# A change to a kernel

A Trainium2 kernel in Tile. Each change is traced through the code before it is run; then its result is given, and at the end why.

## The inputs

From the reference program:

~~~python
D_MODEL = 1024
BATCH = 1
SEQ = 512
DEPTH = 2
HEAD_DIM = 64
SB_HEADS = 8
SB_WIDTH = SB_HEADS * HEAD_DIM
NSA_HEADS = 8
NSA_KV_HEADS = 2
NSA_GROUP = NSA_HEADS // NSA_KV_HEADS
NSA_WIDTH = NSA_HEADS * HEAD_DIM
NSA_KV_WIDTH = NSA_KV_HEADS * HEAD_DIM
NSA_BRANCHES = 3
CMP_LEN = 32
CMP_STRIDE = 16
CMP_HIDDEN = 256
SEL_BLOCK = 64
SEL_TOP_N = 8
WINDOW = 512
Q_BLOCK = 128
ROPE_THETA = 10000.0
NORM_EPS = 1e-6
FORCED_BONUS = 1e4
NEG_INF = -1e30
IN_SPLITS = (SB_WIDTH, SB_WIDTH, SB_WIDTH, SB_WIDTH,
             NSA_WIDTH,
             NSA_KV_WIDTH, NSA_KV_WIDTH,
             NSA_KV_WIDTH, NSA_KV_WIDTH,
             NSA_KV_WIDTH, NSA_KV_WIDTH,
             NSA_BRANCHES * NSA_HEADS,
             NSA_WIDTH,
             D_MODEL, D_MODEL)
N_IN = 4 * SB_WIDTH + NSA_WIDTH + 6 * NSA_KV_WIDTH + NSA_BRANCHES * NSA_HEADS + NSA_WIDTH + 2 * D_MODEL
kernel_name = 'hybrid_stickbreak_nsa_block'
_drawn_inputs = setup_inputs
def setup_inputs(seed: int = 0) -> dict:
    key = jax.random.key(seed)
    ks = jax.random.split(key, 14)
    f32 = jnp.float32
    x = jax.random.normal(ks[0], (BATCH, SEQ, D_MODEL), f32)
    offsets = jax.random.randint(ks[1], (BATCH, 1), 0, SEQ, dtype=jnp.int32)
    positions = (jnp.arange(SEQ, dtype=jnp.int32)[None, :] + offsets).astype(jnp.int32)
    norm_g = 1.0 + 0.02 * jax.random.normal(ks[2], (DEPTH, D_MODEL), f32)
    w_in = jax.random.normal(ks[3], (DEPTH, D_MODEL, N_IN), f32) * D_MODEL ** -0.5
    q_norm_g = 1.0 + 0.02 * jax.random.normal(ks[4], (DEPTH, HEAD_DIM), f32)
    k_norm_g = 1.0 + 0.02 * jax.random.normal(ks[5], (DEPTH, NSA_BRANCHES, HEAD_DIM), f32)
    cmp_pe = 0.1 * jax.random.normal(ks[6], (DEPTH, 2, CMP_LEN, HEAD_DIM), f32)
    cmp_w1 = jax.random.normal(ks[7], (DEPTH, 2, CMP_LEN * HEAD_DIM, CMP_HIDDEN), f32) * (CMP_LEN * HEAD_DIM) ** -0.5
    cmp_b1 = 0.01 * jax.random.normal(ks[8], (DEPTH, 2, CMP_HIDDEN), f32)
    cmp_w2 = jax.random.normal(ks[9], (DEPTH, 2, CMP_HIDDEN, HEAD_DIM), f32) * CMP_HIDDEN ** -0.5
    w_up_a = jax.random.normal(ks[10], (DEPTH, SB_WIDTH, D_MODEL), f32) * SB_WIDTH ** -0.5
    w_up_b = jax.random.normal(ks[11], (DEPTH, NSA_WIDTH, D_MODEL), f32) * NSA_WIDTH ** -0.5
    w_out = jax.random.normal(ks[12], (DEPTH, D_MODEL, D_MODEL), f32) * D_MODEL ** -0.5
    return {'x': x, 'positions': positions, 'norm_g': norm_g, 'w_in': w_in,
            'q_norm_g': q_norm_g, 'k_norm_g': k_norm_g, 'cmp_pe': cmp_pe,
            'cmp_w1': cmp_w1, 'cmp_b1': cmp_b1, 'cmp_w2': cmp_w2,
            'w_up_a': w_up_a, 'w_up_b': w_up_b, 'w_out': w_out}
def setup_inputs(seed=0):
    import zlib
    import numpy as np
    out = dict(_drawn_inputs(seed))
    spreads = {}
    factors = {'norm_g': 5.504, 'q_norm_g': 8.0, 'k_norm_g': 8.0, 'cmp_pe': 4.383, 'cmp_b1': 8.0}
    for name, (base, spread) in spreads.items():
        noise = np.random.default_rng([zlib.crc32(name.encode()), seed]).standard_normal(out[name].shape)
        drawn = base * np.exp(spread * noise) if base else spread * noise
        out[name] = __import__('jax').numpy.asarray(drawn.astype(out[name].dtype))
    for name, factor in factors.items():
        out[name] = (out[name] * factor).astype(out[name].dtype)
    return out
~~~

## The kernel

This version passes the check below. Parts that the changes do not touch are left out, as marked.

~~~python
import heapq
import math
from collections import deque
from contextlib import ExitStack
import numpy as np
import concourse.bass as bass
import concourse.tile as tile
from concourse import mybir
from concourse._compat import with_exitstack
from concourse.masks import make_identity
F32 = mybir.dt.float32
F32R = mybir.dt.float32r
BF16 = mybir.dt.bfloat16
I32 = mybir.dt.int32
AF = mybir.ActivationFunctionType
ALU = mybir.AluOpType
AX = mybir.AxisListType
PSUM = bass.MemoryType.PSUM
P = 128
S = 512
D = 1024
KD = D // P
NT = S // P
DEPTH = 2
NIN = 5912
HD = 64
C_SQ, C_SK, C_SV, C_SZ, C_NQ = 0, 512, 1024, 1536, 2048
C_KC, C_VC, C_KS, C_VS, C_KW, C_VW = 2560, 2688, 2816, 2944, 3072, 3200
C_NG, C_NZ, C_GA, C_GB = 3328, 3352, 3864, 4888
NCMP = 31
EPS = 1e-6
NEG = -1e30
VN = 280
PRIO = 300
FIRST_R = 6
N_WARM = (3, 2, 2, 3)
# ... lines 37 to 43 stand in the diff
N_GATE = 13
@with_exitstack
def kernel_body(
    ctx: ExitStack,
    tc: tile.TileContext,
    x: bass.AP,
    positions: bass.AP,
    norm_g: bass.AP,
    w_in: bass.AP,
    q_norm_g: bass.AP,
    k_norm_g: bass.AP,
    cmp_pe: bass.AP,
    cmp_w1: bass.AP,
    cmp_b1: bass.AP,
    cmp_w2: bass.AP,
    w_up_a: bass.AP,
    w_up_b: bass.AP,
    w_out: bass.AP,
    consts_in: bass.AP,
    out: bass.AP,
    depth: int = DEPTH,
):
    nc = tc.nc
    V, A, T, G = nc.vector, nc.scalar, nc.tensor, nc.gpsimd
    ctx.enter_context(tc.manual_schedule(engines={mybir.EngineType.PE}))
    cp = ctx.enter_context(tc.tile_pool(name="cp", bufs=1))
    hp = ctx.enter_context(tc.tile_pool(name="hp", bufs=KD))
    wraw = ctx.enter_context(tc.tile_pool(name="wraw", bufs=4))
    wsp = ctx.enter_context(tc.tile_pool(name="wsp", bufs=3))
    zp = ctx.enter_context(tc.tile_pool(name="zp", bufs=1))
    gp = ctx.enter_context(tc.tile_pool(name="gp", bufs=1))
    wk = ctx.enter_context(tc.tile_pool(name="wk", bufs=6))
    ps = ctx.enter_context(tc.tile_pool(name="ps", bufs=1, space=PSUM))
    dram = ctx.enter_context(tc.tile_pool(name="dr", bufs=1, space=bass.MemoryType.DRAM))
    def bank(tag, bufs):
        return ps.tile([P, 512], F32, tag=tag, name=tag, bufs=bufs)
    def acc_bank():
        return bank("acc", 2)
    def s_bank():
        return bank("S", 4)
# ... lines 84 to 108 left out
    xs = [dram.tile([KD, P, S], F32, name=f"xs{l}") for l in range(depth)]
    r_bc = cp.tile([P, S], F32, name="r_bc")
    r_col = cp.tile([P, NT], F32, name="r_col")
    cols = cp.tile([P, 32], F32, name="cols")
    with tc.high_priority(offset=3000):
# ... lines 114 to 118 left out
    def order(ins, before):
        tc.add_manual_dep(ins.ins, before.ins.name,
                          mybir.DependencyInfo(mybir.DependencyClass.NoSync, mybir.DependencyReason.DATA),
                          reason="table order")
    def load_table(name, after=()):
# ... lines 124 to 127 left out
    def load_exp_ln(after=()):
        return load_table("natural_log_exp_and_others", after)
    lns, exps, sigs = deque(maxlen=10), deque(maxlen=10), deque(maxlen=2)
    def act_ln(dst, src, **kw):
        lns.append(act_exp(dst, src, AF.Ln, **kw))
    def sigmoid_exp_ln(dst, src):
        A.activation(dst, src, AF.Abs)
        A.activation(dst, dst, AF.Exp, scale=-1.0)
        act_ln(dst, dst, bias=1.0)
        V.scalar_tensor_tensor(dst, src, 0.0, dst, op0=ALU.min, op1=ALU.subtract)
        A.activation(dst, dst, AF.Exp)
    def copy_pool(dst, src):
        G.tensor_scalar(dst, src, 1.0, 0.0, op0=ALU.mult, op1=ALU.add)
# ... lines 141 to 144 left out
    nones = cp.tile([P, P], F32R, name="nones")
    V.tensor_scalar(nones, onesf, -1.0, None, op0=ALU.mult)
    scr = wk.tile([P, P], F32, tag="wk", name="scr")
    G.affine_select(scr, onesf, pattern=[[-1, P]], compare_op=ALU.is_ge, fill=0.0, base=0, channel_multiplier=1)
    ntri = cp.tile([P, P], F32R, name="ntri")
    V.tensor_scalar(ntri, scr, -1.0, None, op0=ALU.mult)
    zero = wk.tile([P, P], F32, tag="wk", name="zero")
    V.memset(zero, 0.0)
    mk_sb = cp.tile([P, P], F32, name="mk_sb")
    V.memset(mk_sb, -NEG)
    G.affine_select(mk_sb, mk_sb, pattern=[[1, P]], compare_op=ALU.is_gt, fill=NEG, base=0, channel_multiplier=-1)
    mk_n = cp.tile([P, 2, P], BF16, name="mk_n")
    mtmp2 = wk.tile([P, P], F32, tag="wk", name="mtmp2")
    G.affine_select(mtmp2, zero, pattern=[[-1, P]], compare_op=ALU.is_ge, fill=NEG, base=0, channel_multiplier=1)
# ... lines 159 to 162 left out
    for i in range(NT):
        G.affine_select(mk_c[:, i], mk_c[:, i], pattern=[[-16, 32]], compare_op=ALU.is_ge, fill=NEG,
# ... lines 165 to 168 left out
    G.affine_select(valid, valid, pattern=[[P, NT]], compare_op=ALU.is_ge, fill=0.0, base=-31, channel_multiplier=1)
# ... lines 170 to 176 left out
        V.tensor_scalar(kt, kt, MAGIC, None, op0=ALU.subtract)
# ... lines 178 to 180 left out
    cos_t = cp.tile([P, S], F32, name="cos_t")
    sin_t = cp.tile([P, S], F32, name="sin_t")
# ... lines 183 to 190 left out
    def act_exp(dst, src, func, **kw):
        ins = A.activation(dst, src, func, **kw)
        if sin_tab.n > 0:
            sin_tab.n -= 1
            order(ins, sin_tab.load)
        return ins
    def angles_load():
        pos_i = wk.tile([P, S], I32, tag="wk", name="pos_i")
        nc.sync.dma_start(pos_i, positions[0:1, :].to_broadcast([P, S]))
        pc.later(LAT["ang"], lambda: angles_reduce(pos_i))
    def angles_reduce(pos_i):
# ... lines 202 to 206 left out
        V.tensor_reduce(mp1, sin_m, axis=AX.X, op=ALU.add)
# ... lines 208 to 210 left out
        pc.later(LAT["sin"], angles_sin)
# ... lines 212 to 222 left out
    def finish_r(hs):
        pr = t_bank()
        T.matmul(pr, onesf, hs.ssq, start=True, stop=True)
        y0 = wk.tile([P, S], F32, tag="wk", name="ry0")
        yy = wk.tile([P, S], F32, tag="wk", name="ryy")
        A.activation(y0, pr, AF.Ln, bias=eps_t, scale=1.0 / D)
        A.activation(y0, y0, AF.Exp, scale=-0.5)
        A.activation(yy, y0, AF.Square)
        vv = wk.tile([P, S], F32, tag="wk", name="rvv")
# ... lines 232 to 238 left out
        A.activation(hs.er, hs.er, AF.Exp, scale=-2.0, bias=lneps)
# ... lines 240 to 244 left out
    def split_x(hs, l, k, xk):
        hh = hp.tile([P, S], F32R, tag="hh", name="hh")
        hl = hp.tile([P, S], F32R, tag="hl", name="hl")
        gc = cols[:, l * KD + k:l * KD + k + 1]
        A.activation(hh, xk, AF.Copy, scale=gc)
        V.scalar_tensor_tensor(hl, xk, gc, hh.bitcast(F32), op0=ALU.mult, op1=ALU.subtract)
        hs.hh.append(hh)
        hs.hl.append(hl)
    def x_block(hs, l, k, xk):
        G.dma_start(xs[l][k], xk)
        sq = wk.tile([P, S], F32, tag="wk", name="xsq")
# ... lines 256 to 265 left out
    class Pacer:
        def __init__(self):
            self.now = 0.0
            self.seq = 0
            self.due = []
            self.fill = deque()
        def tick(self, us):
            self.now += us
        def later(self, us, fn):
            self.seq += 1
            heapq.heappush(self.due, (self.now + us, self.seq, fn))
        def run_due(self, force=False):
            while self.due and (force or self.due[0][0] <= self.now):
                heapq.heappop(self.due)[2]()
                force = False
        def step(self):
            self.run_due()
            if self.fill:
                if next(self.fill[0], "end") == "end":
                    self.fill.popleft()
# ... lines 286 to 290 left out
        def pump(self, us):
            end = self.now + us
            while self.now < end and self.fill:
                self.step()
        def until(self, cond):
            while not cond():
                assert self.step()
# ... lines 298 to 300 left out
    pc = Pacer()
    def mm(out, lhsT, rhs, start, stop, us, **kw):
        T.matmul(out, lhsT, rhs, start=start, stop=stop, **kw)
        pc.tick(us)
    def tr(out, in_, ident):
        T.transpose(out, in_, ident)
        pc.tick(0.11)
    W = H()
    W.plan, W.raw, W.split, W.i, W.ahead, W.first = [], {}, {}, 0, 3, 3
    def w_load(i):
        key = W.plan[i]
        kind, l = key[0], key[1]
        raw = wraw.tile([P, 1120], F32, tag="raw", name="raw")
# ... lines 314 to 317 left out
        elif kind == "pair":
# ... lines 319 to 322 left out
        elif kind == "tok":
            pieces, half = key[2], key[3]
            n = sum(m for _, m in pieces)
# ... lines 326 to 330 left out
        elif kind == "w1":
# ... lines 332 to 334 left out
        elif kind == "up":
            ms = slice(key[2] * P, (key[2] + 1) * P)
# ... lines 337 to 344 left out
        W.raw[i] = rv
    eng = H()
    eng.copy = A.copy
    def w_split(i):
# ... lines 349 to 353 left out
        hi = wsp.tile([P, 1120], F32R, tag="hi", name="whi")[:, :n].rearrange("p (k c) -> p k c", k=rv.shape[1])
        lo = wsp.tile([P, 1120], F32R, tag="lo", name="wlo")[:, :n].rearrange("p (k c) -> p k c", k=rv.shape[1])
        with tc.high_priority(offset=3000 if i < W.first else PRIO):
            for ins in (eng.copy(hi, rv), V.tensor_sub(lo, rv, hi.bitcast(F32))):
                if i < W.first:
                    tc.keep_in_program_order(ins)
# ... lines 360 to 373 left out
    def gemm_k(po, wh, wl, ah, al):
        n = len(ah)
        for k in range(n):
            mm(po, wh[:, k], ah[k], k == 0, False, 0.216)
            mm(po, wl[:, k], ah[k], False, False, 0.216)
            mm(po, wh[:, k], al[k], False, k == n - 1, 0.216)
    def gemm(po, wh, wl, ah, al):
        n = len(ah)
        for k in range(n):
            mm(po, wh[:, k], ah[k], k == 0, False, 0.216)
            yield
            mm(po, wh[:, k], al[k], False, False, 0.216)
            yield
        for k in range(n):
            mm(po, wl[:, k], ah[k], False, k == n - 1, 0.216)
# ... lines 389 to 394 left out
    def proj_tok(l, pieces, evac):
        n = sum(m for _, m in pieces)
        h0 = w_get("tok", l, pieces, 0)
        h1 = w_get("tok", l, pieces, 1)
        for i in range(NT):
            po = acc_bank()
            sl = slice(i * P, (i + 1) * P)
            for k in range(KD):
                wh, wl = (h0, h1)[k // 4]
                hh, hl = hs.hh[k][:, sl], hs.hl[k][:, sl]
                mm(po[:, :n], hh, wh[:, k % 4], k == 0, False, 0.113)
                mm(po[:, :n], hh, wl[:, k % 4], False, False, 0.113)
                mm(po[:, :n], hl, wh[:, k % 4], False, k == KD - 1, 0.113)
                yield
            evac(i, po)
    def wkt(name):
        return wk.tile([P, S], F32, tag="wk", name=name)
    def norm_rope(po, gcol, done):
        xq = wkt("xq")
        sq = wkt("sq")
        with tc.high_priority(offset=PRIO_EV):
            A.activation(sq, po, AF.Square)
            A.activation(xq, po, AF.Copy)
        def rest():
            pm = t_bank()
            mm(pm, blk, sq, True, True, 0.86)
            y0 = wkt("y0")
# ... lines 422 to 425 left out
            yy = wkt("yy")
# ... lines 427 to 437 left out
            G.tensor_mul(qc, xq, cos_t)
            V.tensor_mul(rot, rot, sin_t)
            V.tensor_add(rot, qc, rot)
            done(rot)
        pc.later(LAT["norm"], rest)
    def stack_q(X, q):
        for g in range(2):
            a, b = slice(g * HD, (g + 1) * HD), slice((1 - g) * HD, (2 - g) * HD)
            A.activation(X[a, g], q[a], AF.Copy)
# ... lines 447 to 453 left out
    X_FILL = [('q', 0), ('sq', 1), ('sk', 1), ('sq', 2), ('sk', 2), ('cmp', 0), ('vs', 1), ('mlp', 0), ('sq', 3), ('mlp', 1),
# ... lines 455 to 457 left out
    G_TAGS = [("gv", 4), ("sph0", 2), ("spl0", 2), ("e", 2), ("w", 2), ("sK2", 2), ("gx", 2)]
    def gate_col(a):
        return (C_GA, C_GB)[a % 2] + a // 2 * P
    def g_tile(tag, dt=F32, n=S):
        return gp.tile([P, n], dt, tag=tag, name=tag, bufs=dict(G_TAGS)[tag])
    def fill_plan(l, kind, a):
        if kind == "vs":
# ... lines 465 to 494 left out
    def first_sq(i):
        with tc.high_priority(offset=3000):
            xv = x_sb[i].rearrange("p (h s) -> p h s", h=2)
            keep(A.activation(g_tile("gx"), xv[:, 0], AF.Square, accum_out=ssc[:, 0, 2 * i:2 * i + 1]))
            keep(V.scalar_tensor_tensor(g_tile("gx"), xv[:, 1], 1.0, xv[:, 1], op0=ALU.mult, op1=ALU.mult,
                                        accum_out=ssc[:, 0, 2 * i + 1:2 * i + 2]))
    def first_tr(ks):
        pos = [s_bank() for _ in ks]
        for i in range(NT):
            if len(ks) > 1:
                for _ in range(N_WARM[i]):
                    T.matmul(warm[:, :P], onesf, onesf, start=True, stop=True)
            for po, k in zip(pos, ks):
# ... lines 508 to 510 left out
    def first_x(k, po):
        xk = g_tile(("e", "w", "sph0", "spl0")[k % 4])
        hh = hp.tile([P, S], F32R, tag="hh", name="hh")
        hl = hp.tile([P, S], F32R, tag="hl", name="hl")
        gc = cols[:, k:k + 1]
        with tc.high_priority(offset=3000):
            keep(A.copy(xk, po))
            G.tensor_scalar(hh, xk, gc, 0.0, op0=ALU.mult, op1=ALU.add)
            keep(V.scalar_tensor_tensor(hl, xk, gc, hh.bitcast(F32), op0=ALU.mult, op1=ALU.subtract))
        first_xk.append(xk)
        hs.hh.append(hh)
        hs.hl.append(hl)
    def first_r():
# ... lines 524 to 528 left out
        A.activation(y0, y0, AF.Exp, scale=-0.5)
# ... lines 530 to 534 left out
        for i in range(NT):
            dg = wk.tile([P, P], F32, tag="wk", name="dg")
            V.tensor_scalar(dg, identf, r_col[:, i:i + 1], None, op0=ALU.mult)
            dgs.append(dg)
        return dgs
    def first_r_bc(dgs):
        po = t_bank()
        for i in range(NT):
            mm(po[:, i * P:(i + 1) * P], onesf, dgs[i], True, True, 0.214)
        A.copy(r_bc, po)
        eps_over_r2(hs)
    def first_pe():
# ... lines 547 to 559 left out
        pc.later(8.0, first_pe_t)
    for l in range(depth):
        yt = [zp.tile([P, 2, S], F32, tag="y0", name="y")] + [None] * 3
        hs.er = yt[0][:, 1]
        last = l == depth - 1
        with ExitStack() as lc:
            at = lc.enter_context(tc.tile_pool(name=f"at{l}", bufs=1, reuse_waits="tile"))
            sb_in, n_in, n_q = {}, {}, {}
            w_last = deque(maxlen=2)
            done = set()
# ... lines 570 to 577 left out
            def prep_vs(c):
                def evac_s(i, po):
                    with tc.high_priority(offset=PRIO_EV):
                        V.tensor_scalar(vS[i][:, c * 256:(c + 1) * 256], po[:, :256], r_col[:, i:i + 1], None,
                                        op0=ALU.mult)
                yield from proj_tok(l, VS_P[c], evac_s)
                done.add(("vs", c))
            def prep_vn():
                def evac_n(i, po):
                    with tc.high_priority(offset=PRIO_EV):
                        A.activation(vN[:, i], po[:, :VN], AF.Copy, scale=r_col[:, i:i + 1])
# ... lines 589 to 592 left out
                done.add("vn")
            def prep_cmp():
                for f in f_v:
                    V.memset(f[:, :, :, :, NCMP:], 0.0)
                for a, c in ((0, C_KC), (1, C_VC)):
                    po = yield from proj(l, "col", c)
                    ct = wkt("ct")
                    with tc.high_priority(offset=PRIO_EV):
                        V.tensor_mul(ct, po, r_bc)
                    for g in range(2):
                        gs = slice(g * HD, (g + 1) * HD)
                        pe_v = pe_t[gs, l, a].rearrange("p (k t) -> p k t", t=2)
                        src = ct[gs].rearrange("p (c k t) -> p k t c", k=8, t=2)
                        def block(hf, a=a, g=g, src=src, pe_v=pe_v):
                            for t in range(2):
                                V.tensor_tensor(
                                    f_v[hf][t * HD:(t + 1) * HD, :, a, g, 0:NCMP],
                                    src[:, :, t, hf:hf + NCMP],
                                    pe_v[:, hf * 8:(hf + 1) * 8, t:t + 1].to_broadcast([HD, 8, NCMP]),
                                    op=ALU.add)
                        block(0)
                        pc.later(F_GAP[a][g], lambda block=block: block(1))
            def prep_k(b):
                po = yield from proj(l, "col", (C_KS, C_KW)[b])
                def fin(kk):
                    kv = kk.rearrange("p (i k) -> p i k", i=NT)
                    for g in range(2):
                        gs = slice(g * HD, (g + 1) * HD)
                        A.activation(kN1[g][gs, :, b], kv[gs], AF.Copy)
                        A.dma_start(kN1[g][(1 - g) * HD:(2 - g) * HD, :, b].bitcast(F32), kN1[g][gs, :, b].bitcast(F32))
                        V.tensor_sub(kN2[gs, :, b], kv[gs], kN1[g][gs, :, b].bitcast(F32))
                    done.add(("k", b))
                norm_rope(po, cols[:, 18 + 3 * l + 1 + b:18 + 3 * l + 2 + b], fin)
            mlp = H()
            def prep_mlp(q):
                wm = [w_get("w1", l, a, q) for a in range(2)]
                if q == 0:
                    mlp.u = at.tile([P, 256], F32, name="mlp_u")
                    b1t = wk.tile([P, 256], F32, tag="wk", name="b1t")
                    for a in range(2):
                        nc.sync.dma_start(b1t[a * HD:(a + 1) * HD], cmp_b1[l, a:a + 1].to_broadcast([HD, 256]))
                        nc.sync.dma_start(w2t[:, a], cmp_w2[l, a].rearrange("(t p) d -> p t d", p=P))
                    nc.sync.dma_start(gkc, k_norm_g[l, 0:1].to_broadcast([HD, HD]))
                    mlp.acc = b1t
                po = acc_bank()
                for k in range(4):
                    kc = q * 4 + k
                    for a in range(2):
                        mm(po[a * HD:(a + 1) * HD, :256], f_t[kc // 8][:, kc % 8, a * HD:(a + 1) * HD],
                           wm[a][:, k], k == 0, k == 3, 0.44)
                        yield
                with tc.high_priority(offset=PRIO_EV):
                    V.tensor_add(mlp.u, po[:, :256], mlp.acc)
                mlp.acc = mlp.u
                if q == 3:
                    mlp_act()
            def mlp_act():
                with tc.high_priority(offset=PRIO_SB):
                    u1 = mlp.u
                    s1 = g_tile("e", n=256)
                    sigmoid_exp_ln(s1, u1)
                    V.tensor_mul(u1, u1, s1)
                    pc.later(LAT["mlp_t"], lambda: mlp_t(u1))
            def mlp_t(u1):
                with tc.high_priority(offset=PRIO_SB):
# ... lines 658 to 666 stand in the diff
            def mlp_w2(ht, hv2):
                with tc.high_priority(offset=PRIO_SB):
                    pt = t_bank()
                    for t in range(2):
                        mm(pt[0:HD, 0:HD], ht[:, t, 0:HD], w2t[:, 0, t], t == 0, t == 1, 0.2, skip_group_check=True)
                    for t in range(2):
                        mm(pt[:, HD:P], hv2[:, t].rearrange("p a c -> p (a c)"), w2t[:, 1, t], t == 0, t == 1, 0.2,
                           skip_group_check=True)
                    kc_t = at.tile([HD, HD], F32, name="kc_t")
                    V.tensor_copy(kc_t, pt[0:HD, 0:HD])
                    for i2 in range(2):
                        for g in range(2):
                            rs = slice(i2 * HD + g * 32, i2 * HD + g * 32 + 32)
                            V.tensor_copy(vcz[rs, i2, g * HD:(g + 1) * HD], pt[rs, HD:P])
                    ksq = at.tile([HD, HD], F32, name="ksq")
                    ksv = at.tile([HD, 4], F32, name="ksv")
                    A.activation(ksq, kc_t, AF.Square, accum_out=ksv[:, 0:1])
                    V.tensor_scalar(ksv[:, 0:1], ksv[:, 0:1], 1.0 / HD, EPS, op0=ALU.mult, op1=ALU.add)
                    A.activation(ksv[:, 1:2], ksv[:, 0:1], AF.Ln)
                    A.activation(ksv[:, 1:2], ksv[:, 1:2], AF.Exp, scale=-0.5)
                    V.tensor_mul(ksv[:, 2:3], ksv[:, 1:2], ksv[:, 1:2])
                    V.tensor_mul(ksv[:, 2:3], ksv[:, 2:3], ksv[:, 0:1])
                    V.tensor_scalar(ksv[:, 2:3], ksv[:, 2:3], -0.5, 1.5, op0=ALU.mult, op1=ALU.add)
                    V.tensor_mul(ksv[:, 3:4], ksv[:, 2:3], ksv[:, 1:2])
# ... lines 691 to 699 left out
                    pc.later(LAT["mlp_k"], lambda: mlp_k(kr))
            def mlp_k(kr):
                with tc.high_priority(offset=PRIO_SB):
# ... lines 703 to 705 left out
                    A.activation(kC[:, :, 0], ptv, AF.Copy)
                    for g in range(2):
                        a, b = slice(g * HD, (g + 1) * HD), slice((1 - g) * HD, (2 - g) * HD)
                        V.tensor_sub(kC[a, g, 1], ptv[a, g], kC[a, g, 0].bitcast(F32))
                        V.memset(kC[b, g, 1].bitcast(F32), 0.0)
                    done.add("cmp")
            def sb_tiles(j):
                R = H()
                R.sX = px.tile([P, 2, S], F32R, tag="sX", name="sX", bufs=2)
                R.sK1 = px.tile([P, 2, S], F32R, tag="sK1", name="sK1", bufs=2)
                R.sK2 = g_tile("sK2", F32R)
                return R
            def sb_evac_q(R, po):
                q = wkt("q")
                with tc.high_priority(offset=PRIO_EV):
                    V.scalar_tensor_tensor(q, po, 0.125, r_bc, op0=ALU.mult, op1=ALU.mult)
                    stack_q(R.sX, q)
            def sb_evac_k(R, po):
                kk = wkt("kk")
                with tc.high_priority(offset=PRIO_EV):
                    V.tensor_mul(kk, po, r_bc)
                    for g in range(2):
                        gs = slice(g * HD, (g + 1) * HD)
                        A.activation(R.sK1[gs, g], kk[gs], AF.Copy)
                        A.dma_start(R.sK1[(1 - g) * HD:(2 - g) * HD, g].bitcast(F32), R.sK1[gs, g].bitcast(F32))
                        V.tensor_sub(R.sK2[gs], kk[gs], R.sK1[gs, g].bitcast(F32))
# ... lines 732 to 735 left out
            def proj_sbk(j):
                po = yield from proj(l, "col", C_SK + j * P)
                sb_evac_k(sb_in[j], po)
                pc.later(LAT["sb"], lambda: done.add(("sb", j)))
            def set_nX(j, q):
                nX = at.tile([P, 2, S], F32R, tag="nX", name="nX", bufs=2)
                stack_q(nX, q)
                n_in[j] = nX
            def proj_nq(j):
                po = yield from proj(l, "pair", C_NQ + j * HD)
                def fin(q):
                    if j < 2:
                        set_nX(j, q)
                    else:
                        n_q[j] = g_tile("gx")
                        V.tensor_copy(n_q[j], q)
                    done.add(("q", j))
                norm_rope(po, cols[:, 16 + l:17 + l], fin)
            def proj_z(j):
                zt = py.tile([P, 2, S], F32, tag="P", name="zt", bufs=5)
                for b, key in enumerate((("col", C_SZ + j * P), ("pair", C_NZ + j * HD))):
                    po = yield from proj(l, *key)
                    with tc.high_priority(offset=PRIO_EV):
                        V.tensor_mul(zt[:, b], po, r_bc)
                sg = py.tile([P, 2, S], F32, tag="P", name="sg", bufs=5)
                if j == 0:
                    tanh_table = load_table("exp_and_others", lns)
                th = A.activation(sg, zt, AF.Tanh, scale=0.5)
                if j == 0:
                    order(th, tanh_table)
                if ("o", j) in done:
                    V.scalar_tensor_tensor(zt, sg, 1.0, zt, op0=ALU.add, op1=ALU.mult)
                    V.scalar_tensor_tensor(yt[j], yt[j], 0.5, zt, op0=ALU.mult, op1=ALU.mult)
                else:
                    V.scalar_tensor_tensor(yt[j][:, 1], sg[:, 1], 1.0, zt[:, 1], op0=ALU.add, op1=ALU.mult)
                    V.scalar_tensor_tensor(zt[:, 0], sg[:, 0], 1.0, zt[:, 0], op0=ALU.add, op1=ALU.mult)
                    V.scalar_tensor_tensor(yt[j][:, 0], yt[j][:, 0], 0.5, zt[:, 0], op0=ALU.mult, op1=ALU.mult)
                done.add(("z", j))
            gates = {}
            g_tags = [t for t, b in G_TAGS for _ in range(b)]
            def proj_g(a):
                po = yield from proj(l, "col", gate_col(a))
                g = g_tile(g_tags[a])
# ... lines 779 to 863 stand in the diff
            def cmp_qk(j):
                nX = n_in[j]
                pt = t_bank()
                pcv = pt.rearrange("p (i g u c) -> p i g u c", i=NT, g=2, u=2)
                for i in range(NT):
                    qs = slice(i * P, (i + 1) * P)
                    for g in range(2):
                        mm(pcv[:, i, g].rearrange("p u c -> p (u c)"), nX[:, g, qs],
                           kC[:, g].rearrange("p u c -> p (u c)"), True, True, 0.107)
                sc = py.tile([P, NT, 2, 32], F32, tag="sc", name="sc", bufs=1)
                st = py.tile([P, 3, NT, 2], F32, tag="st", name="st", bufs=2)
                with tc.high_priority(offset=PRIO):
                    V.tensor_tensor(sc, pcv[:, :, :, 0], mk_c[:, :, None, :].to_broadcast([P, NT, 2, 32]), op=ALU.add)
                    V.tensor_add(sc, sc, pcv[:, :, :, 1])
                V.tensor_reduce(st[:, 0], sc, axis=AX.X, op=ALU.max)
                V.tensor_sub(sc, sc, st[:, 0, :, :, None].to_broadcast([P, NT, 2, 32]))
                A.activation(sc, sc, AF.Exp)
                V.tensor_reduce(st[:, 1], sc, axis=AX.X, op=ALU.add)
                V.reciprocal(st[:, 2], st[:, 1])
                gcmp = vN[:, :, 256:264].rearrange("p i (g r) -> p i g r", g=2)[:, :, :, j]
                V.tensor_mul(st[:, 2], st[:, 2], gcmp)
                V.tensor_mul(st[:, 2], st[:, 2], valid[:, :, None].to_broadcast([P, NT, 2]))
                V.tensor_mul(sc, sc, st[:, 2, :, :, None].to_broadcast([P, NT, 2, 32]))
                return sc
            def cmp_t(sc):
# ... lines 889 to 892 left out
                pcT = py.tile([P, 2, P], F32, tag="pcT", name="pcT", bufs=1)
                A.activation(pcT.rearrange("p t q -> p (t q)"), pt[:, :256], AF.Copy)
                return pcT
            def cmp_pv(pcT):
                o = o_bank()
                for i in range(NT):
                    mm(o[:, i * P:(i + 1) * P], vcz[:, i % 2], pcT[:, i // 2], i == 0, False, 0.22,
                       skip_group_check=True)
# ... lines 901 to 903 left out
            def nsa_qk(j, i):
                nX = n_in[j]
                qs = slice(i * P, (i + 1) * P)
# ... lines 907 to 909 left out
                pr = [py.tile([P, NT, 2, P], F32, tag="P", name="pr", bufs=5) for _ in range(2)]
                mx = py.tile([P, 2, 2, 2], F32, tag="mx", name="mx", bufs=3)
                dn = py.tile([P, 2, 2, 2], F32, tag="dn", name="dn", bufs=3)
                rc = py.tile([P, 2, 2], F32, tag="rc", name="rc", bufs=3)
                sb = [[s_bank() for _ in halves] for _ in range(2)]
                for hf, (a, b) in enumerate(halves):
                    w = (b - a) * 256
                    for g in range(2):
                        gs = slice(g * HD, (g + 1) * HD)
                        mm(sb[g][hf][:, :w], nX[gs, g, qs], kN2[gs, a:b].rearrange("p k t c -> p (k t c)"),
                           True, False, w * .00022)
                for hf, (a, b) in enumerate(halves):
                    w = (b - a) * 256
                    for g in range(2):
                        mm(sb[g][hf][:, :w], nX[:, g, qs], kN1[g][:, a:b].rearrange("p k t c -> p (k t c)"),
                           False, b < nk, w * .00043)
                for g in range(2):
                    mm(sb[g][-1][:, w - 256:w], identb, mk_n.rearrange("p t c -> p (t c)"), False, True, 0.11)
                for g in range(2):
                    sbk = []
                    for hf, (a, b) in enumerate(halves):
                        sbk.append(sb[g][hf][:, :(b - a) * 256].rearrange("p (k t c) -> p t k c", t=2, c=P))
# ... lines 932 to 934 left out
                    for hf, (a, b) in enumerate(halves):
                        for t in range(2):
                            exps.append(A.activation(pr[g][:, a:b, t], sbk[hf][:, t], AF.Exp,
# ... lines 938 to 946 left out
            def nsa_t(pr, i, gap):
                pTs = []
                for kb in range(i + 1):
                    pt = t_bank()
                    ptv = pt.rearrange("p (g t q) -> p g t q", g=2, t=2)
                    for g in range(2):
                        for t in range(2):
                            tr(ptv[:, g, t], pr[g][:, kb, t], identf)
                    pT = py.tile([P, 2, 2, P], F32, tag="pT", name="pT", bufs=NT)
                    with tc.high_priority(offset=PRIO_SB):
                        A.activation(pT.rearrange("p g t q -> p (g t q)"), pt, AF.Copy)
                    pTs.append(pT)
                    pc.pump(gap)
                return pTs
            def nsa_pv(o, pTs, i):
                qs = slice(i * P, (i + 1) * P)
                for kb, pT in enumerate(pTs):
                    for t in range(2):
                        for g in range(2):
                            mm(o[g * HD:(g + 1) * HD, qs], vN[:, kb, t * P + g * HD:t * P + (g + 1) * HD],
                               pT[:, g, t], False, kb == i and t == 1, 0.115, skip_group_check=True)
            def nsa_o(j, o):
                if ("z", j) in done:
                    V.scalar_tensor_tensor(yt[j][:, 1], o, 0.5, yt[j][:, 1], op0=ALU.mult, op1=ALU.mult)
                else:
                    A.activation(yt[j][:, 1], o, AF.Copy)
                done.add(("o", j))
            fills = {"sq": proj_sbq, "sk": proj_sbk, "vs": prep_vs, "cmp": lambda a: prep_cmp(), "k": prep_k,
                     "mlp": prep_mlp, "vn": lambda a: prep_vn(), "q": proj_nq, "g": proj_g, "z": proj_z}
            eng.copy = copy_pool if l > 0 else A.copy
            with ExitStack() as lx:
                px = lx.enter_context(tc.tile_pool(name=f"px{l}", bufs=1, reuse_waits="tile"))
                vS = [g_tile("gv") for _ in range(NT)]
                R = sb_in[0] = sb_tiles(0)
# ... lines 981 to 990 left out
                def first_mm(k, u, part=(0, 1)):
                    wh, wl = pq[u]
                    if 0 in part:
                        mm(po[u], wh[:, k], hs.hh[k], k == 0, False, 0.216)
                        mm(po[u], wl[:, k], hs.hh[k], False, False, 0.216)
                    if 1 in part:
                        mm(po[u], wh[:, k], hs.hl[k], False, k == KD - 1, 0.216)
                if l == 0:
                    for k, b in enumerate(pos4):
# ... lines 1000 to 1009 left out
                    for k, xk in enumerate(first_xk):
# ... lines 1011 to 1013 left out
                    pq[1] = w_get("col", l, C_SK)
                    for k in range(KD):
                        if k >= 4:
                            first_mm(k, 0, (0,))
                        first_mm(k, 0, (1,))
                    for k in range(KD):
                        if k == FIRST_R:
                            with tc.high_priority(offset=2000):
                                first_r_bc(dgs)
                        first_mm(k, 1)
                    pc.later(9.0, first_pe)
                    pc.later(1.0, angles_load)
                else:
                    for k in range(KD):
                        first_mm(k, 0)
                    for k in range(KD):
                        if k == 0:
                            with tc.high_priority(offset=PRIO_SB):
                                finish_r(hs)
                        first_mm(k, 1)
                    pc.later(2.0, finish_r_col)
                eng.copy = copy_pool
                sb_evac_q(R, po[0])
                sb_evac_k(R, po[1])
# ... lines 1038 to 1053 stand in the diff
                    if 1 <= t <= NS:
                        sb_cs(t - 1)
                    if t < NS:
# ... lines 1057 to 1063 stand in the diff
                sc = cmp_qk(0)
                pr = {0: nsa_qk(0, 0)}
                ready = pc.now + Y_LAT[0]
                o, pTs = None, None
                for u in range(17):
                    j, i = u // NT, u % NT
                    pc.pump(ready - pc.now)
                    if i == 0 and u < 16:
                        pcT = cmp_t(sc)
                    if u > 0:
                        nsa_pv(o, pTs, (u - 1) % NT)
                        if i == 0:
                            nsa_o(j - 1, o)
                    if u == 16:
                        break
                    if u < 15:
                        j2 = (u + 1) // NT
                        pc.until(lambda: j2 in n_in)
                        pr[u + 1] = nsa_qk(j2, (u + 1) % NT)
                        ready = pc.now + Y_LAT[(u + 1) % NT]
                        if i == 2 and j < 2:
                            pc.until(lambda: ("q", j + 2) in done)
                            set_nX(j + 2, n_q[j + 2])
                    pTs = nsa_t(pr.pop(u), i, Y_GAP)
                    if i == 0:
                        o = cmp_pv(pcT)
# ... lines 1090 to 1096 stand in the diff
            up = lc.enter_context(tc.tile_pool(name=f"up{l}", bufs=1, reuse_waits="tile"))
            yh, yl = [], []
            for b in range(2):
                for j in range(4):
                    th = up.tile([P, S], F32R, name=f"yh{b}{j}")
                    tl = up.tile([P, S], F32R, name=f"yl{b}{j}")
                    A.activation(th, yt[j][:, b], AF.Copy)
                    V.tensor_sub(tl, yt[j][:, b], th.bitcast(F32))
                    yh.append(th)
                    yl.append(tl)
            def run(g):
                try:
                    while True:
                        next(g)
                except StopIteration as e:
                    return e.value
            for a in range(N_GATE, 2 * KD):
                run(proj_g(a))
            sig_table = load_table("sigmoid_and_others", exps)
            mh, ml = [], []
            for m in range(KD):
                ga, gb = gates[2 * m], gates[2 * m + 1]
                for g in (ga, gb):
                    sigs.append(A.activation(g, g, AF.Sigmoid))
                    order(sigs[-1], sig_table)
                hi, lo = w_get("up", l, m)
                for b, g in enumerate((ga, gb)):
                    po = s_bank()
                    bs = slice(b * 4, b * 4 + 4)
# ... lines 1126 to 1128 left out
                if m < 4:
                    t2 = zp.tile([P, 2, S], F32R, tag=f"y{m}", name="m")
                    th, tl = t2[:, 0], t2[:, 1]
                else:
                    th = up.tile([P, S], F32R, name=f"mh{m}")
                    tl = up.tile([P, S], F32R, name=f"ml{m}")
                A.activation(th, ga, AF.Copy)
                V.tensor_sub(tl, ga, th.bitcast(F32))
                mh.append(th)
                ml.append(tl)
            if not last:
                hs2 = new_h(g_tile("gx"))
            for n in range(KD):
                hi, lo = w_get("out", l, n)
                po = acc_bank()
                xo = g_tile("gv")
                nc.sync.dma_start(xo, xs[l][n])
                gemm_k(po, hi, lo, mh, ml)
                xk = g_tile("e")
# ... lines 1148 to 1151 left out
                else:
                    def store(n=n, xk=xk):
# ... lines 1154 to 1156 left out
                        xo2 = g_tile("w").rearrange("p (i c) -> p i c", i=NT)
                        A.activation(xo2.rearrange("p i c -> p (i c)"), pt, AF.Copy)
                        nc.sync.dma_start(out[0].rearrange("(i p) c -> p i c", p=P)[:, :, n * P:(n + 1) * P], xo2)
                    pc.later(2.0, store)
                    pc.run_due()
            while pc.due:
                pc.run_due(force=True)
# ... lines 1164 to 1168 left out
_OUTS = [((1, S, D), 'float32')]
# ... lines 1170 to 1176 left out
def kernel(**inputs):
    import concourse.bacc as _bacc
    from concourse.bass_utils import run_bass_kernel_spmd as _run
# ... lines 1180 to 1182 left out
    for name, a in given:
        arrays[f"in_{name}_dram"] = a
        args.append(nc.dram_tensor(f"in_{name}_dram", a.shape, mybir.dt.from_np(a.dtype), kind="ExternalInput").ap())
    for i, (shape, dtype) in enumerate(_OUTS):
        dt = mybir.dt.from_np(np.dtype(dtype))
        args.append(nc.dram_tensor(f"out_{i}_dram", shape, dt, kind="ExternalOutput").ap())
# ... lines 1189 to 1192 left out
~~~

## The check

Each version is built for the chip and then run in the instruction-level simulator with its race detector on. The run must end, and the outputs must be finite and agree with the reference within bounds. A version can fail by a data race, a semaphore race, a deadlock, NaN or inf, wrong values, a read of memory that it has not written, or a refusal by the build. The simulator fills memory that was never written with NaN and refuses most reads of bytes that still belong to an earlier tile. Tile gives a tile its slot at its first write; tiles of one tag take their slots in the order in which the code first writes them, while other ready work may be reordered; a deadlock over slots is found when the kernel is built.

## Change 1, to the kernel above

~~~diff
--- before.py
+++ after.py
@@ -37,7 +37,8 @@
 LAT = {'norm': 5.0, 'mlp_t': 9.0, 'mlp_w2': 3.5, 'mlp_k': 16.0, 'sb0': 3.8, 'sb': 4.5, 'ang': 1.5, 'sin': 0.5}
 PRIO_SB = 600
 PRIO_EV = 900
-X_GAP = (3.5, 3.4)
+X_GAP = (4.8, 4.3)
+STEPS = ((3, 2), (1,), (0,))
 Y_GAP = 1.5
 F_GAP = ((6.0, 8.0), (5.0, 7.0))
 Y_LAT = (7.3, 6.9, 6.9, 8.8)
@@ -658,9 +659,10 @@
                     pt = t_bank()
                     for t in range(2):
                         tr(pt[:, t * P:(t + 1) * P], u1[:, t * P:(t + 1) * P], identf)
-                    ht = g_tile("w", n=256).rearrange("p (t c) -> p t c", t=2)
+                    h4 = wkt("h4")
+                    ht = h4[:, :256].rearrange("p (t c) -> p t c", t=2)
                     V.tensor_copy(ht.rearrange("p t c -> p (t c)"), pt[:, :256])
-                    hv2 = g_tile("w", n=256).rearrange("p (t a c) -> p t a c", t=2, a=2)
+                    hv2 = h4[:, 256:].rearrange("p (t a c) -> p t a c", t=2, a=2)
                     for t in range(2):
                         V.tensor_copy(hv2[:, t], ht[:, t:t + 1, HD:P].to_broadcast([P, 2, HD]))
                     pc.later(LAT["mlp_w2"], lambda: mlp_w2(ht, hv2))
@@ -779,85 +781,102 @@
                 with tc.high_priority(offset=PRIO_EV):
                     V.tensor_mul(g, po, r_bc)
                 gates[a] = g
+            def sb_step(t):
+                j, s = t // len(STEPS), t % len(STEPS)
+                cols_of, n = [], 0
+                for kb in STEPS[s]:
+                    cols_of.append((kb, slice(n, n + S - kb * P)))
+                    n += S - kb * P
+                return j, s, cols_of, n
             def sb_qk(t):
-                j, kb = t // NT, NT - 1 - t % NT
+                j, s, cols_of, n = sb_step(t)
                 R = sb_in[j]
-                n = S - kb * P
-                ks = slice(kb * P, (kb + 1) * P)
                 zb = [s_bank() for _ in range(2)]
-                for h, z in enumerate(zb):
-                    gs = slice(h * HD, (h + 1) * HD)
-                    mm(z[:, :n], R.sK2[gs, ks], R.sX[gs, h, kb * P:], True, False, n * .00022)
-                for h, z in enumerate(zb):
-                    mm(z[:, :n], R.sK1[:, h, ks], R.sX[:, h, kb * P:], False, True, n * .00043)
+                for kb, c in cols_of:
+                    ks = slice(kb * P, (kb + 1) * P)
+                    for h, z in enumerate(zb):
+                        gs = slice(h * HD, (h + 1) * HD)
+                        mm(z[:, c], R.sK2[gs, ks], R.sX[gs, h, kb * P:], c.start == 0, False, (S - kb * P) * .00022,
+                           skip_group_check=True)
+                for kb, c in cols_of:
+                    ks = slice(kb * P, (kb + 1) * P)
+                    for h, z in enumerate(zb):
+                        mm(z[:, c], R.sK1[:, h, ks], R.sX[:, h, kb * P:], False, True, (S - kb * P) * .00043,
+                           skip_group_check=True)
                 with tc.high_priority(offset=PRIO_SB):
                     for h in range(2):
                         z = zb[h]
                         e = g_tile("e")
-                        V.tensor_tensor(z[:, :P], z[:, :P], mk_sb, op=ALU.min)
+                        m = len(cols_of)
+                        zd = z[:, :m * P].rearrange("p (m c) -> p m c", m=m)
+                        V.tensor_tensor(zd, zd, mk_sb[:, None, :].to_broadcast([P, m, P]), op=ALU.min)
                         act_exp(e[:, :n], z[:, :n], AF.Abs)
                         A.activation(e[:, :n], e[:, :n], AF.Exp, scale=-1.0)
                         act_ln(e[:, :n], e[:, :n], bias=1.0)
                         V.scalar_tensor_tensor(e[:, :n], z[:, :n], 0.0, e[:, :n], op0=ALU.max, op1=ALU.add)
                         R.e[h] = e
-                R.z[kb] = zb
+                R.z[s] = zb
             def sb_split(t):
-                j, kb = t // NT, NT - 1 - t % NT
+                j, s, cols_of, n = sb_step(t)
                 R = sb_in[j]
-                n = S - kb * P
                 with tc.high_priority(offset=PRIO_SB):
                     for h in range(2):
                         e = R.e[h]
-                        sp = [g_tile(f"sp{t}0", F32R) if kb == 0 else px.tile([P, n], F32R, tag=f"sp{t}{kb}", name="sp", bufs=2)
+                        sp = [g_tile(f"sp{t}0", F32R) if s == 2 else px.tile([P, n], F32R, tag=f"sp{t}{s + 1}", name="sp", bufs=2)
                               for t in "hl"]
-                        ins = A.activation(sp[0], e[:, :n], AF.Copy)
+                        ins = A.activation(sp[0][:, :n], e[:, :n], AF.Copy)
                         for i in w_last:
                             order(ins, i)
-                        V.tensor_sub(sp[1], e[:, :n], sp[0].bitcast(F32))
-                        R.sp[h, kb] = sp
-                        if kb == NT - 1:
+                        V.tensor_sub(sp[1][:, :n], e[:, :n], sp[0][:, :n].bitcast(F32))
+                        R.sp[h, s] = sp
+                        if s == 0:
                             R.sum[h] = px.tile([P, 2 * P], F32, tag="sum", name="sum", bufs=2)
-                            copy_pool(R.sum[h][:, P:], e[:, :P])
-                        elif kb > 0:
-                            G.tensor_add(R.sum[h][:, P * (kb - 1):], R.sum[h][:, P * (kb - 1):], e[:, P:n])
-                            if kb == 2:
-                                copy_pool(R.sum[h][:, :P], e[:, :P])
+                            G.tensor_add(R.sum[h][:, P:], e[:, :P], e[:, 2 * P:n])
+                            copy_pool(R.sum[h][:, :P], e[:, P:2 * P])
+                        elif s == 1:
+                            G.tensor_add(R.sum[h], R.sum[h], e[:, P:n])
             def sb_cs(t):
-                j, kb = t // NT, NT - 1 - t % NT
+                j, s, cols_of, n = sb_step(t)
                 R = sb_in[j]
-                n = S - kb * P
-                R.w[kb] = []
+                R.w[s] = []
                 for h in range(2):
-                    z = R.z[kb][h]
-                    for kk in (kb + 1, kb) if kb < NT - 1 else (kb,):
-                        off = (kk - kb) * P
+                    z = R.z[s][h]
+                    sp = R.sp[h, s]
+                    if s == 0:
+                        parts = [(ntri, sp, slice(0, P), slice(0, P)), (nones, sp, slice(0, P), slice(2 * P, 3 * P)),
+                                 (ntri, sp, slice(P, 3 * P), slice(P, 3 * P))]
+                    else:
+                        parts = [(nones, R.sp[h, s - 1], slice(P * (2 - s), 3 * P), slice(P, n)),
+                                 (ntri, sp, slice(0, n), slice(0, n))]
+                    for m, (tri, src, a, b) in enumerate(parts):
                         for u in range(2):
-                            mm(z[:, off:n], ntri if kk == kb else nones, R.sp[h, kk][u], False,
-                               kk == kb and u == 1, 0.04 + (n - off) * .00034, skip_group_check=True)
+                            mm(z[:, b], tri, src[u][:, a], False, m == len(parts) - 1 and u == 1,
+                               0.04 + (b.stop - b.start) * .00034, skip_group_check=True)
                     w = g_tile("w")
                     with tc.high_priority(offset=PRIO_SB):
                         w_last.append(act_exp(w[:, :n], z[:, :n], AF.Exp))
-                    R.w[kb].append(w)
-                if 0 < kb < NT - 1:
+                    R.w[s].append(w)
+                if s < 2:
                     for h in range(2):
-                        sb_sum(R, h, kb, n - P)
-            def sb_sum(R, h, kb, n):
-                h0, l0 = (u[:, P:] for u in R.sp[h, kb])
-                s = R.sum[h][:, P * (kb - 1):] if kb == 2 else R.sum[h]
+                        sb_sum(R, h, s)
+            def sb_sum(R, h, s):
+                c = slice(2 * P, 3 * P) if s == 0 else slice(P, 3 * P)
+                h0, l0 = (u[:, c] for u in R.sp[h, s])
+                sm = R.sum[h][:, P:] if s == 0 else R.sum[h]
                 with tc.high_priority(offset=PRIO_SB):
-                    copy_pool(h0, s)
-                    G.tensor_sub(l0, s, h0.bitcast(F32))
+                    copy_pool(h0, sm)
+                    G.tensor_sub(l0, sm, h0.bitcast(F32))
             def sb_pv(t):
-                j, kb = t // NT, NT - 1 - t % NT
+                j, s, cols_of, n = sb_step(t)
                 R = sb_in[j]
-                n = S - kb * P
-                if kb == NT - 1:
+                if s == 0:
                     R.o = o_bank()
-                for h in range(2):
-                    gs = slice(h * HD, (h + 1) * HD)
-                    mm(R.o[gs, kb * P:], vS[kb][:, (2 * j + h) * HD:(2 * j + h + 1) * HD], R.w[kb][h][:, :n],
-                       kb == NT - 1, kb == 0, n * .0009, skip_group_check=True)
-                if kb == 0:
+                for kb, c in cols_of:
+                    for h in range(2):
+                        gs = slice(h * HD, (h + 1) * HD)
+                        mm(R.o[gs, kb * P:], vS[kb][:, (2 * j + h) * HD:(2 * j + h + 1) * HD], R.w[s][h][:, c],
+                           kb == NT - 1, kb == 0, (S - kb * P) * .0009, skip_group_check=True)
+                if s == 2:
                     if j:
                         yt[j] = zp.tile([P, 2, S], F32, tag=f"y{j}", name="y")
                     A.activation(yt[j][:, 0], R.o, AF.Copy)
@@ -1038,16 +1057,16 @@
                 pc.later(LAT["sb0"] if l else 6.0, lambda: done.add(("sb", 0)))
                 pc.fill.append(prep_vs(0))
                 pc.fill.extend([fills[kind](a) for kind, a in X_FILL])
-                NS = 4 * NT
+                NS = 4 * len(STEPS)
                 for t in range(NS + 2):
                     if t >= 2:
-                        pc.until(lambda: ("vs", (t - 2) // (2 * NT)) in done)
+                        pc.until(lambda: ("vs", (t - 2) // (NS // 2)) in done)
                         sb_pv(t - 2)
                     if t < NS:
-                        j = t // NT
+                        j = t // len(STEPS)
                         pc.until(lambda: ("sb", j) in done)
                         R = sb_in[j]
-                        if t % NT == 0:
+                        if t % len(STEPS) == 0:
                             R.sp, R.z, R.w, R.e, R.sum = {}, {}, {}, {}, {}
                         sb_qk(t)
                     pc.pump(X_GAP[0])
@@ -1057,7 +1076,6 @@
                         sb_split(t)
                     pc.pump(X_GAP[1])
                 pc.until(lambda: "cmp" in done and "vn" in done and ("k", 1) in done and ("q", 0) in done)
-            import sys; print('YSTART', pc.now, len(pc.fill), file=sys.stderr)
             with ExitStack() as ly:
                 py = ly.enter_context(tc.tile_pool(name=f"py{l}", bufs=1, reuse_waits="tile"))
                 pc.fill.extend([fills[kind](a) for kind, a in Y_FILL])
@@ -1090,7 +1108,6 @@
                     if i == 2 and j < 3:
                         pc.until(lambda: j + 1 in n_in)
                         sc = cmp_qk(j + 1)
-                import sys; print('LEFT', pc.now, len(pc.fill), file=sys.stderr)
                 pc.drain()
         eng.copy = A.copy
         with ExitStack() as lc:
~~~

### Trace

1. Inventory.
 - Constants: `X_GAP` rises and `STEPS = ((3, 2), (1,), (0,))` is new.
 - `mlp_t`: `ht` and `hv2` leave tag "w" for one `wkt("h4")` tile (tag "wk", 6 slots).
 - `sb_step`, `sb_qk`, `sb_split`, `sb_cs`, `sb_sum`, `sb_pv`: the unit becomes step s, with key blocks 3 and 2 packed into one S bank. Tags `sph1/spl1`, `sph2/spl2`, `sum`, "e" and "w" are touched; `sph3/spl3` vanish.
 - Loop: `NS = 12`, new divisors. Two prints go, and they carry no waits.

2. `sb_step` by hand. s=0: kb 3 gets columns 0:128, kb 2 gets 128:384, n=384. s=1: kb 1 gets 0:384. s=2: kb 0 gets 0:512. The widest is 512 fp32, exactly one bank. t=0 gives j=0, s=0; t=7 gives j=2, s=1; t=11 gives j=3, s=2.

3. Does the packed bank start correctly? The first pass issues, per h, `z[:, 0:128]` with `c.start == 0` true, then `z[:, 128:384]` with start false. The Trainium skill's PSUM page says that first_mm clears the bits of the whole 2 KiB bank on the quadrants written, and that a later matmul without it overwrites where the bit is clear. Columns 128:384 are therefore overwritten, not added to stale data. The sK1 pass finds every bit set and adds. The two heads use separate banks. If kb 2 had also carried a start, kb 3's bits would have been lost, but it does not.

4. The mask. For m=2, `zd` covers 0:256. Columns 0:128 are kb 3's diagonal; 128:256 are queries 256..383 of kb 2, its diagonal. For m=1 it is the first block. The operands are one PSUM and one SBUF input with fp32 output, legal for VectorE. The write leaves the bits set, so `sb_cs` adds onto the masked values.

5. `sb_split` shapes. s=0 uses `sph1` at [P, 384], s=1 `sph2` at [P, 384], s=2 `g_tile("sph0")` at 512. The `t` inside the comprehension is local to it. Per buffer the px widths were 384+256+128=768 and are now 384+384=768, so there is no growth. All written slices are `:n`, and later reads stay inside them.

6. `sum`. At s=0, `sum[:, P:]` = e[0:128] (kb 3, queries 384..511) + e[256:384] (kb 2, the same queries). `sum[:, :P]` = e[128:256], kb 2 at queries 256..383. Both halves are written before any reader. At s=1 it adds e[128:384], kb 1 at queries 256..511. The columns agree. GpSimd touches only SBUF here, elementwise on the same partitions.

7. `sb_cs` at s=0: ntri on sp 0:128 into z 0:128; nones on sp 0:128 (kb 3) into z 256:384 (kb 2, queries 384..511); ntri on sp 128:384 into z 128:384. That is the full suffix sum for both blocks. At s=1: nones on `R.sp[h, 0]` columns 128:384 into z 128:384, queries 256..511. At s=2: nones on `R.sp[h, 1]` 0:384 into z 128:512, queries 128..511. The widths are 256 and 384 on both sides.

8. Do those sources hold cumulative values? `sb_sum` at s=0 replaces columns 256:384 with `sum[:, P:]` = kb 2 + kb 3. Columns 128:256 stay plain kb 2, which is complete because kb 3 has nothing at those queries. At s=1 columns 128:384 become kb 1+2+3, while 0:128 stays kb 1. Could `sum` have advanced early? Iteration t emits `sb_cs(t - 1)` before `sb_split(t)`, so `sb_sum` for s=0 precedes the s=1 addition, and Tile orders the write after the read. The overwrite of sp follows the matmuls that read the plain values, which Tile also tracks.

9. Stop flags: at s=0 the last matmul, with stop set, covers 128:384 only, so 0:128 ends without one. Would the Exp read a bad value? The PSUM page says last_mm has no observable effect, and `skip_group_check=True` is set. Values are unaffected.

10. `sb_pv`. s=0 writes `R.o[gs, 384:]` with start, then `R.o[gs, 256:]` without. Columns 256:384 have clear bits and are overwritten; 384:512 add. Weights come from `R.w[0][h][:, 0:128]` and `[:, 128:384]`, matching step 2. The heads sit on disjoint quadrants. s=2 copies `R.o` out after kb 0.

11. Slots over iterations. S banks: `sb_qk(t)` takes the pair of t-2, whose `sb_cs(t - 2)` was emitted in iteration t-1; four suffice. "w": `sb_cs(t - 1)` needs `sb_pv(t - 2)`, emitted at the top of iteration t. `sph1` of j is last read by `sb_cs(3j+1)` in iteration 3j+2, and the next write is iteration 3j+3. `sph2` is last read in 3j+3 and rewritten in 3j+4. `sum` is last read in 3j+2 and rewritten in 3j+3.

12. The MLP chain against a fixed PE order. `ht` in "w" could have waited on an `sb_pv` issued behind `mlp_w2`, since the second gap of 4.3 exceeds `mlp_w2`'s 3.5. `h4` in "wk" removes that wait. Does `s1` in "e" bring back such a cycle? If emitted between `sb_qk(t)` and `sb_split(t)`, it waits for that split. The PE reader `mlp_t` is 9.0 later, beyond the 4.8 gap, so it comes after `sb_cs(t - 1)` and the split. The `until` calls run when no e tile is pending.

13. Can `h4` exhaust "wk"? It lives 3.5. A `norm_rope` body holds `xq`, `sq`, then `y0`, `yy`, with `qc` and `rot` as names for `yy` and `sq`; next to `h4` that fits 6. Part of that body and of `mlp_w2` is left out, so some doubt stays. `h4[:, 256:]` is 256 wide = 2·2·64, and both halves are written before `mlp_w2` reads them.

14. Loop waits. `(t - 2) // 6` is 0 for j 0,1 and 1 for j 2,3, matching `prep_vs`'s four heads per half. `sb_in[j]` is guarded by `("sb", j)`. `sX` for j=2 needs `sb_qk(2)`; its projection falls near 32 units of fill, and `sb_qk(2)` near 24. Even if it came early, only the evacuation would wait. Total pumping is 14·9.1=127 against 18·6.9=124, so the later phase starts with similar work left.

15. Weighing. Indices, bits, sums and slot lifetimes all close. The riskiest new access is kb 2's no-start write into the shared bank, closed by `c.start == 0` on kb 3's matmul ahead of it on the same queue. What remains is a slot cycle over "wk" through unseen lines. The forecast is a pass.

Verdict before the run: it passes the check (chance of passing: 88 in 100).

### Result

The version passed the check.

## Why change 1 passed

A near version deadlocked:

~~~text
DeadlockException: Deadlock detected!
Tile w_6433 (needed by I-6434, InstTensorCopy from kernel.py::663) is waiting for a slot of tag 'w' (without tag= or offset=, a tile's tag is its name) of pool 'gp' (bufs=2); all of that tag's slots are held by w_6406, w_6414.
Tile whi_6566 (needed by I-6568, InstTensorScalarPtr from kernel.py::141) is waiting for a slot of tag 'hi' of pool 'wsp' (bufs=3); all of that tag's slots are held by whi_6293, whi_6300, whi_6477.
[cut]
~~~

From that version to this one:

~~~diff
--- before.py
+++ after.py
@@ -660,7 +660,8 @@
                     for t in range(2):
                         tr(pt[:, t * P:(t + 1) * P], u1[:, t * P:(t + 1) * P], identf)
-                    ht = g_tile("w", n=256).rearrange("p (t c) -> p t c", t=2)
+                    h4 = wkt("h4")
+                    ht = h4[:, :256].rearrange("p (t c) -> p t c", t=2)
                     V.tensor_copy(ht.rearrange("p t c -> p (t c)"), pt[:, :256])
-                    hv2 = g_tile("w", n=256).rearrange("p (t a c) -> p t a c", t=2, a=2)
+                    hv2 = h4[:, 256:].rearrange("p (t a c) -> p t a c", t=2, a=2)
                     for t in range(2):
                         V.tensor_copy(hv2[:, t], ht[:, t:t + 1, HD:P].to_broadcast([P, 2, HD]))
~~~

The easiest place to break was `mlp_t`. PE is under `manual_schedule`, so its work keeps program order. The two "w" slots are filled in `sb_cs(t - 1)` and released only by the matmuls of `sb_pv(t - 1)`, issued after `pc.pump(X_GAP[1])`. `mlp_w2` falls due 3.5 after `mlp_t`, and the new gap is 4.3. If both fire inside it, `mlp_w2`'s matmuls precede `sb_pv` on PE. With `ht` in "w", its copy waits for slots that `sb_pv` frees, while `sb_pv` stands behind matmuls that need `ht`.

The near run prints this: `w_6433`, needed by I-6434, an InstTensorCopy, waits while `w_6406` and `w_6414` hold both slots. These are likely the two heads' weights. The `whi_6566` wait is likely a consequence. `h4 = wkt("h4")` moves both `ht` and `hv2` to "wk", which `sb_pv` does not release. In the kernel before the change `ht` also used "w", but the gap was 3.4, below 3.5, which likely protected it (a pump can overrun by a step).

That slots are granted at first write is stated under the check; the fixed PE order comes from `manual_schedule` in the code. The packed bank also holds: kb 3 alone has `c.start == 0`, and the PSUM page says that a later matmul without `first_mm` overwrites where bits are clear.

On a chip. No chip run of this version is shown, and a pass in the simulator leaves that open.

The trace in hindsight. Step 12 decided it: it named the "w" wait on an `sb_pv` behind `mlp_w2` and compared 4.3 with 3.5, which the near run's deadlock bears out. Recounted: widths 384+256+128 = 384+384 = 768; 14·9.1 = 127.4 and 18·6.9 = 124.2; `c.start == 0` holds for kb 3 only at s=0.

Step 13 rested on left-out lines of `norm_rope` and `mlp_w2`, and counted only `norm_rope`'s tiles beside `h4`. Step 14's 32 against 24 was an estimate, and its "only the evacuation would wait" was not tested. The pass settles both doubts for this build: no slot cycle over "wk" or `sX` arose.

To carry over. When a change lengthens the filler window between two groups of manually ordered PE matmuls, check each deferred helper that can fire wholly inside it: a tile that its own PE work needs must not wait for a slot that only the later PE group releases.
